# A change to a kernel

A Trainium2 kernel in Tile for eight cores. Each change is traced through the code before it is run; then its result is given, and at the end why.

## The inputs

From the reference program:

~~~python
D_MODEL = 2048
BATCH = 1
SEQ = 512
DEPTH = 1
CHUNK = 64
D_MIX = D_MODEL
SB_HEADS = 8
SB_HEAD_DIM = 128
SB_WIDTH = SB_HEADS * SB_HEAD_DIM
SB_BLOCK = 128
SG_GROUPS = 8
SG_WIDTH = D_MIX - SB_WIDTH
SG_GROUP_DIM = SG_WIDTH // SG_GROUPS
SG_BLOCK = 128
IN_WIDTH = 3 * SB_WIDTH + 2 * SG_WIDTH
PEER_HEADS = 8
PEER_N_KEYS = 128
PEER_N_EXPERTS = PEER_N_KEYS * PEER_N_KEYS
PEER_KEY_DIM = 128
PEER_TOPK = 16
PEER_TOKEN_BLOCK = 128
RMS_EPS = 1e-6
kernel_name = 'hybrid_stickbreak_gmlp_peer'
_drawn_inputs = setup_float32
def setup_float32(seed: int = 0) -> dict:
    key = jax.random.key(0)
    ks = jax.random.split(key, 16)
    f32 = jnp.float32
    nrm = lambda k, shape, scale: jax.random.normal(k, shape, f32) * scale
    gain = lambda k, shape: 1.0 + 0.02 * jax.random.normal(k, shape, f32)
    return {
        'x': jax.random.normal(ks[0], (BATCH, SEQ, D_MODEL), f32),
        'norm_mix': gain(ks[1], (DEPTH, D_MODEL)),
        'w_in': nrm(ks[2], (DEPTH, D_MODEL, IN_WIDTH), D_MODEL ** -0.5),
        'q_norm': gain(ks[3], (DEPTH, SB_HEAD_DIM)),
        'k_norm': gain(ks[4], (DEPTH, SB_HEAD_DIM)),
        'sg_norm': gain(ks[5], (DEPTH, SG_GROUPS, SG_GROUP_DIM)),
        'sg_w': nrm(ks[6], (DEPTH, SG_GROUPS, SG_BLOCK, SG_BLOCK), SG_BLOCK ** -0.5),
        'sg_b': 1.0 + 0.1 * jax.random.normal(ks[7], (DEPTH, SG_GROUPS, SG_BLOCK), f32),
        'out_norm_sb': gain(ks[8], (DEPTH, SB_WIDTH)),
        'out_norm_sg': gain(ks[9], (DEPTH, SG_WIDTH)),
        'w_out': nrm(ks[10], (DEPTH, D_MIX, D_MODEL), D_MIX ** -0.5),
        'norm_ffn': gain(ks[11], (DEPTH, D_MODEL)),
        'peer_w_query': nrm(ks[12], (DEPTH, D_MODEL, PEER_HEADS * 2 * PEER_KEY_DIM), D_MODEL ** -0.5),
        'peer_sub_keys': nrm(ks[13], (DEPTH, 2, PEER_N_KEYS, PEER_KEY_DIM), PEER_KEY_DIM ** -0.5),
        'peer_u': nrm(ks[14], (DEPTH, PEER_N_EXPERTS, D_MODEL), D_MODEL ** -0.5),
        'peer_v': nrm(ks[15], (DEPTH, PEER_N_EXPERTS, D_MODEL), PEER_HEADS ** -0.5),
    }
def setup_float32(seed=0):
    import zlib
    import numpy as np
    out = dict(_drawn_inputs(seed))
    spreads = {}
    factors = {'q_norm': 5.451,
     'k_norm': 5.368,
     'sg_norm': 4.2,
     'out_norm_sb': 3.449,
     'out_norm_sg': 3.451,
     'norm_ffn': 3.034}
    for name, (base, spread) in spreads.items():
        noise = np.random.default_rng([zlib.crc32(name.encode()), seed]).standard_normal(out[name].shape)
        drawn = base * np.exp(spread * noise) if base else spread * noise
        out[name] = __import__('jax').numpy.asarray(drawn.astype(out[name].dtype))
    for name, factor in factors.items():
        out[name] = (out[name] * factor).astype(out[name].dtype)
    return out
def setup_inputs():
    return {k: jnp.asarray(v).astype(jnp.bfloat16) for k, v in setup_float32(0).items()}
~~~

## The kernel

This version passes the check below. Parts that the changes do not touch are left out, as marked.

~~~python
from contextlib import ExitStack
import concourse.bass as bass
from concourse import mybir
from concourse.masks import make_identity
BF = mybir.dt.bfloat16
F32 = mybir.dt.float32
U32 = mybir.dt.uint32
AF = mybir.ActivationFunctionType
ALU = mybir.AluOpType
AX = mybir.AxisListType
GROUPS = [list(range(8))]
EPS = 1e-6
NEG = -3.0e38
KB = 1024
ET = mybir.EngineType
def input_shard_spec():
    s = ("core_a", "core_b", "hbm")
    return {
        "peer_w_query": (None, None, s),
        "peer_u": (None, s, None),
        "peer_v": (None, s, None),
        "sg_w": (None, s, None, None),
        "sg_b": (None, s, None),
        "sg_norm": (None, s, None),
        "out_norm_sb": (None, s),
        "out_norm_sg": (None, s),
    }
def kernel(tc, ins, outs):
    nc = tc.nc
    out = outs[0]
    with ExitStack() as es:
        const = es.enter_context(tc.sbuf_pool(name="const", bufs=1))
        uvp = es.enter_context(tc.sbuf_pool(name="uvp", bufs=1))
        ph = es.enter_context(tc.sbuf_pool(name="ph", bufs=1))
# ... lines 35 to 37 left out
        psu = es.enter_context(tc.psum_pool(name="psu", bufs=2))
        es.enter_context(tc.manual_schedule(engines={ET.PE, ET.DVE, ET.Activation}))
        def big(name):
            return psb.tile([128, 512], F32, name=name, tag="big")
        def tpb(name):
            return pst.tile([128, 1024], BF, name=name, tag="tp")
        def tpf(name):
            return pst.tile([128, 512], F32, name=name, tag="tp")
        def utp(name):
            return psu.tile([128, 1024], BF, name=name, tag="utp")
        def sm(shape, name, dt=F32):
            return small.tile(shape, dt, name=name, tag=name)
        pid = nc.sync.partition_id()
        xt = [ph.tile([128, 4, 512], BF, name=f"x{c}", offset=c * 4 * KB) for c in range(4)]
        prow = const.tile([16, 128], BF, name="prow")
        prowq = const.tile([2, 128], BF, name="prowq")
        prows = const.tile([3, 128], BF, name="prows")
# ... lines 55 to 57 left out
        for c in range(4):
            w_c = ph.tile([128, 4, 640], BF, name=f"win{c}", offset=40 * KB + c * 5 * KB)
            win.append(w_c)
        def load_w(c, s):
            src = wn[0, c * 512:(c + 1) * 512, bass.ds(pid * 128 + s * 1024, 128)]
            nc.sync.dma_start(out=win[c][:, :, s * 128:(s + 1) * 128], in_=src.rearrange("(k p) c -> p k c", p=128))
# ... lines 64 to 69 left out
        for s_ in (4, 3, 2):
            for c in range(4):
                load_w(c, s_)
        nc.sync.dma_start(out=prows[0:1, :], in_=ins["sg_norm"][0, :, :])
        nc.sync.dma_start(out=prows[1:2, :], in_=ins["out_norm_sb"][:, :])
        nc.sync.dma_start(out=prows[2:3, :], in_=ins["out_norm_sg"][:, :])
        nfrow = const.tile([1, 256], BF, name="nfrow")
        nc.sync.dma_start(out=nfrow[:].rearrange("o (a w) -> o a w", a=4),
                          in_=ins["norm_ffn"].rearrange("o (a w) -> o a w", a=4)[:, :, bass.ds(pid * 64, 64)])
        sgb = const.tile([1, 128], BF, name="sgb")
        nc.sync.dma_start(out=sgb[:], in_=ins["sg_b"][0, :, :])
        sgw = const.tile([128, 128], BF, name="sgw")
        nc.sync.dma_start(out=sgw[:], in_=ins["sg_w"][0, 0, :, :])
        skey = const.tile([128, 2, 128], BF, name="skey")
        nc.sync.dma_start(out=skey[:], in_=ins["peer_sub_keys"][0].rearrange("s n k -> n s k"))
        x_own = const.tile([128, 4, 256], BF, name="x_own")
# ... lines 86 to 88 left out
        zsel = const.tile([128, 15], F32, name="zsel")
        warm = const.tile([128, 512], BF, name="warm")
# ... lines 91 to 93 left out
        omask = const.tile([128, 8], F32, name="omask")
        nc.sync.dma_start(out=omask[:], in_=zsel[:, bass.ds(7 - pid, 8)])
        ident = const.tile([128, 128], BF, name="ident")
        make_identity(nc, ident[:])
        identf = const.tile([128, 128], F32, name="identf")
        make_identity(nc, identf[:])
        ones = const.tile([128, 128], BF, name="ones")
        nc.gpsimd.memset(ones[:], 1.0)
        onesf = const.tile([128, 128], F32, name="onesf")
        nc.gpsimd.memset(onesf[:], 1.0)
        negones = const.tile([128, 128], BF, name="negones")
        nc.gpsimd.memset(negones[:], -1.0)
        negtri = const.tile([128, 128], BF, name="negtri")
        nc.gpsimd.affine_select(out=negtri[:], in_=negones[:], pattern=[[-1, 128]], compare_op=ALU.is_ge,
                                fill=0.0, base=0, channel_multiplier=1)
        zeros = const.tile([128, 128], BF, name="zeros")
        nc.gpsimd.memset(zeros[:], 0.0)
        maskneg = const.tile([128, 128], BF, name="maskneg")
        nc.gpsimd.affine_select(out=maskneg[:], in_=zeros[:], pattern=[[1, 128]], compare_op=ALU.is_gt,
                                fill=-30000.0, base=0, channel_multiplier=-1)
        eps = const.tile([128, 1], F32, name="eps")
        nc.gpsimd.memset(eps[:], EPS)
        eps2 = const.tile([128, 1], F32, name="eps2")
        nc.gpsimd.memset(eps2[:], EPS * EPS)
        iota = const.tile([128, 128, 16], BF, name="iota")
        nc.gpsimd.iota(iota[:], pattern=[[1, 128], [0, 16]], base=0, channel_multiplier=0,
                       allow_small_or_imprecise_dtypes=True)
        iota16 = const.tile([128, 16, 64], BF, name="iota16")
        nc.gpsimd.iota(iota16[:], pattern=[[1, 16], [0, 64]], base=0, channel_multiplier=0,
                       allow_small_or_imprecise_dtypes=True)
        nc.scalar.preload_act_table_set("natural_log_exp_and_others")
        def rstd_act(dst, src, scale, bias=eps):
            nc.scalar.activation(dst, src, AF.Ln, scale=scale, bias=bias[:, 0:1])
            nc.scalar.activation(dst, dst, AF.Exp, scale=-0.5)
        def hilo(pay, src, o=512, n=4):
            nc.vector.tensor_copy(pay[:, o:o + n], src)
            nc.vector.tensor_tensor(out=pay[:, o + n:o + 2 * n], in0=src, in1=pay[:, o:o + n], op=ALU.subtract)
        def sumhilo(dst, allv, o=512, n=4):
            v = allv[:, :, o:o + 2 * n].rearrange("p r (h t) -> p t h r", h=2)
            nc.vector.tensor_reduce(out=dst, in_=v, axis=AX.XY, op=ALU.add)
        wP = tpf("wP")
        for _ in range(7):
# ... lines 136 to 138 left out
        gmix = const.tile([128, 16], F32, name="gmix")
# ... lines 140 to 142 left out
        junk = ph.tile([128, 512], BF, name="junk", offset=20 * KB)
        junk2 = ph.tile([128, 512], BF, name="junk2", offset=22 * KB)
        hT = ph.tile([128, 16, 512], BF, name="hT", offset=24 * KB)
        qP = big("qP")
        kP = big("kP")
        def xtr(c):
# ... lines 149 to 155 left out
            for e in range(2):
# ... lines 157 to 161 left out
                for k in range(2):
# ... lines 163 to 166 left out
                    else:
                        nc.scalar.activation(hT[:, kt, :], tp[:, k * 512:(k + 1) * 512], AF.Copy,
                                             scale=gmix[:, kt:kt + 1])
        def xmm(c, s_, p):
            for k in range(4):
                kt = c * 4 + k
                nc.tensor.matmul(p[:], win[c][:, k, s_ * 128:(s_ + 1) * 128], hT[:, kt, :], start=kt == 0, stop=kt == 15)
# ... lines 174 to 180 left out
        dge = ph.tile([128, 4, 128], BF, name="dge", offset=12 * KB)
# ... lines 182 to 186 left out
        def bcast_diag(col, n, pool, name):
            dgs = []
            for t in range(n):
                dg = pool(f"{name}dg{t}")
                nc.vector.tensor_scalar(out=dg[:], in0=identf[:], scalar1=col[:, t:t + 1], scalar2=None, op0=ALU.mult)
                dgs.append(dg)
            return dgs
        def bcast_rows(dst, dgs, name):
            p = tpf(name + "P")
            for t, dg in enumerate(dgs):
                nc.tensor.matmul(p[:, t * 128:(t + 1) * 128], onesf[:], dg[:], start=True, stop=True)
            nc.vector.tensor_copy(dst, p[:, 0:len(dgs) * 128])
        def uvt(name, slot):
            return uvp.tile([128, 2048], BF, name=name, offset=slot * 4 * KB)
        US = (0, 1, 2, 3, 4, 3, 4, 0, 1, 18, 19, 3, 4, 5, 6, 2)
        UT = (7, 8, 9, 10, 11, 12, 13, 14, 15, 16, 7, 8, 9, 10, 11, 12)
        VT = (17, 0, 1, 18, 13, 19, 3, 14, 4, 5, 6, 2, 15, 16, 7, 8)
        us = [None] * 16
        ut = [None] * 16
        wo = [None, None]
        wq = [None, None]
        def load_u(g, eng=nc.sync):
            us[g] = uvt(f"us{g}", US[g])
            src = ins["peer_u"][0, g * 128:(g + 1) * 128, :].rearrange("(m j) (a f) -> a j m f", m=4, a=4)
            dst = us[g][:].rearrange("p (m f) -> p m f", m=4)
            for a in range(4):
                eng.dma_start(out=dst[a * 32:(a + 1) * 32, :, :], in_=src[a])
        def utrans(*gs):
            for g in gs:
                ut[g] = uvt(f"ut{g}", UT[g])
                nc.vector.transpose(ut[g][:].bitcast(U32).rearrange("p (b m j) -> p b m j", b=8, m=4),
                                    us[g][:].bitcast(U32).rearrange("p (m b u) -> p b m u", m=4, b=8))
        def utv(g, i):
            return ut[g][:].rearrange("p (b e par) -> p b par e", b=8, par=2)[:, i // 2, i % 2, :]
# ... lines 221 to 230 left out
        wqs = ins["peer_w_query"][0].rearrange("(a h r u q) c -> h a u r (q c)", a=4, h=2, r=4, u=32)
        def load_wq(h):
            wq[h] = uvt(f"wq{h}", (2, 17)[h])[:].rearrange("p (r c) -> p r c", r=4)
            for a in range(4):
                nc.sync.dma_start(out=wq[h][a * 32:(a + 1) * 32, :, :], in_=wqs[h, a])
        def keep_warm(n):
            for _ in range(n):
                wk_ = utp("wk")
                nc.tensor.matmul(wk_[:].bitcast(F32), warm[:, 0:128], warm[:], start=True, stop=True)
        def wcol(kt, s, n=1):
            return win[kt // 4][:, kt % 4, s * 128:(s + n) * 128]
        with tc.sbuf_pool(name="att", bufs=1) as att:
            def projT(s_, name, kts_=range(16), p=None):
                p = p or big(name)
                for kt in kts_:
                    nc.tensor.matmul(p[:], wcol(kt, s_), hT[:, kt, :], start=kt == 0, stop=kt == 15)
                return p
            def projt(s_, name, ts=(0, 1, 2, 3), p=None):
                p = p or big(name)
                for t in ts:
                    for kt in range(16):
                        nc.tensor.matmul(p[:, t * 128:(t + 1) * 128], hT[:, kt, t * 128:(t + 1) * 128], wcol(kt, s_),
                                         start=kt == 0, stop=kt == 15)
                return p
            qsq = att.tile([128, 512], BF, name="qsq")
            ksq = att.tile([128, 512], BF, name="ksq")
# ... lines 257 to 260 left out
            gqk = const.tile([128, 2], F32, name="gqk")
# ... lines 262 to 264 left out
            kms = psu.tile([128, 512], F32, name="kms", tag="utp")
# ... lines 266 to 268 left out
            dgs = bcast_diag(rsr, 4, lambda nm: att.tile([128, 128], F32, name=nm, tag="dgx", bufs=4), "rbx")
            gP = projt(4, "gP", (0,))
            def qk2(qP_, ms, gain, name):
                rs = att.tile([128, 512], F32, name="qkrs", bufs=2)
                rstd_act(rs[:], ms[:], 1.0 / 128, eps2)
                dst = att.tile([128, 512], F32, name=name + "n")
                nc.vector.scalar_tensor_tensor(out=dst[:], in0=qP_[:], scalar=gain, in1=rs[:],
                                               op0=ALU.mult, op1=ALU.mult)
                return dst
            qn = qk2(qP, qms, gqk[:, 0:1], "q")
            kn = qk2(kP, kms, gqk[:, 1:2], "k")
            rbx = ph.tile([128, 512], F32, name="rbx", offset=17 * KB)
# ... lines 281 to 283 left out
            z2 = psu.tile([128, 512], F32, name="z2", tag="utp")
            zv = [z0[:, 0:512], z13[:, 0:384], z2[:, 0:256], z13[:, 384:512]]
            grp = [(z13, 512), (z0, 512), (z2, 256)]
            for j in (3, 1, 0, 2):
                nc.tensor.matmul(zv[j], kn[:, j * 128:(j + 1) * 128], qn[:, j * 128:512], start=j != 1, stop=True,
                                 skip_group_check=j == 1)
                nc.tensor.matmul(zv[j][:, 0:128], ident[:], maskneg[:], start=False, stop=True, skip_group_check=True)
            projt(4, "gP", (1, 2, 3), gP)
            uP = projT(3, "uP")
# ... lines 293 to 295 left out
            def nabs(i):
                z_, n = grp[i]
                ab[i] = ph.tile([128, n], F32, name=f"ab{i}", offset=i * 2 * KB)
                nc.scalar.activation(ab[i][:], z_[:, 0:n], AF.Abs)
                nc.scalar.activation(ab[i][:], ab[i][:], AF.Exp, scale=-1.0)
                nc.scalar.activation(ab[i][:], ab[i][:], AF.Ln, bias=1.0)
            def softp(i):
                z_, n = grp[i]
                f = ph.tile([128, n], F32, name=f"sp{i}", offset=6 * KB + i * 2 * KB)
                nc.vector.scalar_tensor_tensor(out=f[:], in0=z_[:, 0:n], scalar=0.0, in1=ab[i][:],
                                               op0=ALU.max, op1=ALU.add)
                sph[i] = att.tile([128, n], BF, name=f"sph{i}")
                spl[i] = att.tile([128, n], BF, name=f"spl{i}")
                nc.vector.tensor_copy(sph[i][:], f[:])
                nc.vector.tensor_tensor(out=spl[i][:], in0=f[:], in1=sph[i][:], op=ALU.subtract)
# ... lines 311 to 314 left out
            us_ = ph.tile([128, 512], F32, name="us_", offset=20 * KB)
            nc.vector.tensor_tensor(out=us_[:], in0=uP[:], in1=rbx[:], op=ALU.mult)
            uT = att.tile([128, 512], BF, name="uT")
            vg = att.tile([128, 512], F32, name="vg")
            for t in range(4):
                nc.scalar.activation(vg[:, t * 128:(t + 1) * 128], gP[:, t * 128:(t + 1) * 128], AF.Gelu,
                                     scale=rsr[:, t:t + 1])
            nc.scalar.activation(uT[:], us_[:], AF.Gelu)
            nc.scalar.preload_act_table_set("natural_log_exp_and_others")
            ssv = sm([128, 4], "ssv")
            vsq = ph.tile([128, 512], F32, name="vsq", offset=22 * KB)
# ... lines 326 to 329 left out
            vb = att.tile([128, 4, 128], BF, name="vb")
            nc.vector.tensor_tensor(out=vb[:], in0=vg[:].rearrange("p (t c) -> p t c", t=4),
                                    in1=rsv[:].unsqueeze(2).to_broadcast([128, 4, 128]), op=ALU.mult)
            vP = [None, None]
            def v_mm(t):
                h = t // 2
                if t % 2 == 0:
                    vP[h] = big(f"vP{h}")
                for kt in range(16):
                    nc.tensor.matmul(vP[h][:, (t % 2) * 128:(t % 2 + 1) * 128], hT[:, kt, t * 128:(t + 1) * 128], wcol(kt, 2),
                                     start=kt == 0, stop=kt == 15)
            v_mm(0)
            gp2 = tpb("gp2")
            nc.tensor.transpose(gp2[:, 0:3], prows[0:3, :], ident[0:3, 0:3])
            nc.tensor.transpose(gp2[:, 128:256], sgw[:], ident[:])
            nc.tensor.transpose(gp2[:, 256:384], skey[:, 0, :], ident[:])
            nc.tensor.transpose(gp2[:, 384:512], skey[:, 1, :], ident[:])
            bBp = psu.tile([128, 512], F32, name="bBp", tag="utp")
            nc.tensor.matmul(bBp[:, 0:128], ones[0:1, :], sgb[0:1, :], start=True, stop=True)
            nc.tensor.matmul(bBp[:, 128:384], ones[0:1, :], nfrow[0:1, :], start=True, stop=True)
            gains = const.tile([128, 3], F32, name="gains")
            nc.vector.tensor_copy(gains[:], gp2[:, 0:3])
            sgwT = const.tile([128, 128], BF, name="sgwT")
            nc.vector.tensor_copy(sgwT[:], gp2[:, 128:256])
            nc.vector.memset(sgwT[64:128, 0:64], 0.0)
            skT = const.tile([128, 2, 128], BF, name="skT")
            bB = const.tile([128, 384], F32, name="bB")
            def pay_y(src, gain, name, n=512):
                pay = att.tile([128, n + n // 64], BF, name=name + "pay")
                sq = att.tile([128, n], BF, name=name + "ysq")
                nc.scalar.activation(sq[:], src, AF.Square)
                nc.vector.tensor_scalar(out=pay[:, 0:n], in0=src, scalar1=gain, scalar2=None, op0=ALU.mult)
                return pay, sq
            def ss_mm(sq, name, n=512):
                sp = tpf(name + "ss")
                for t in range(n // 128):
                    nc.tensor.matmul(sp[:, t:t + 1], sq[:, t * 128:(t + 1) * 128], ones[:, 0:1], start=True, stop=True)
                return sp[:, 0:n // 128]
            hv = [[sph[1][:, 0:512], spl[1][:, 0:512]], [sph[0][:, 0:384], spl[0][:, 0:384]],
                  [sph[2][:, 0:256], spl[2][:, 0:256]], [sph[0][:, 384:512], spl[0][:, 384:512]]]
            wj = [None] * 4
            def mass(j):
                n = 512 - 128 * j
                z_ = zv[j]
                for jj in range(3, j, -1):
                    for p in range(2):
                        nc.tensor.matmul(z_[:, 128 * (jj - j):n], negones[:], hv[jj][p], start=False, stop=False,
                                         skip_group_check=True)
                for p in range(2):
                    nc.tensor.matmul(z_[:, 0:n], negtri[:], hv[j][p], start=False, stop=p == 1, skip_group_check=True)
            def weight(j):
                n = 512 - 128 * j
                wj[j] = att.tile([128, n], BF, name=f"w{j}")
                nc.scalar.activation(wj[j][:], zv[j][:, 0:n], AF.Exp)
            vv = att.tile([128, 512], BF, name="vv")
            def vv_t(t):
                nc.scalar.activation(vv[:, t * 128:(t + 1) * 128], vP[t // 2][:, (t % 2) * 128:(t % 2 + 1) * 128], AF.Copy,
                                     scale=rsr[:, t:t + 1])
            nc.scalar.copy(bB[:], bBp[:, 0:384])
            mass(3)
            mass(2)
            v_mm(1)
            mass(1)
            mass(0)
            for j in (3, 2, 1, 0):
                weight(j)
            nc.scalar.copy(skT[:].rearrange("p s n -> p (s n)"), gp2[:, 256:512])
            vv_t(0)
            vv_t(1)
            v_mm(2)
            mP = psu.tile([128, 512], F32, name="mP", tag="utp")
            for t in range(4):
                nc.tensor.matmul(mP[:, t * 128:(t + 1) * 128], vb[:, t, :], sgwT[:], start=True, stop=True)
            ysg = att.tile([128, 512], F32, name="ysg")
            nc.vector.scalar_tensor_tensor(out=ysg[:].rearrange("p (t c) -> p t c", t=4),
                                           in0=mP[:].rearrange("p (t c) -> p t c", t=4), scalar=gains[:, 0:1],
                                           in1=bB[:, 0:128].unsqueeze(1).to_broadcast([128, 4, 128]),
                                           op0=ALU.mult, op1=ALU.add)
            nc.vector.tensor_tensor(out=ysg[:], in0=ysg[:], in1=uT[:], op=ALU.mult)
            pay_sg, sq_sg = pay_y(ysg[:], gains[:, 2:3], "sg")
            v_mm(3)
            vv_t(2)
            vv_t(3)
            hilo(pay_sg, ss_mm(sq_sg, "sg"))
            utrans(0)
            yP = [big(f"yP{h}") for h in range(2)]
            for h in range(2):
                nj = 2 * h + 2
                for j in range(nj):
                    c0 = max(h * 256, j * 128)
                    nc.tensor.matmul(yP[h][:, c0 - h * 256:256], vv[:, j * 128:(j + 1) * 128],
                                     wj[j][:, c0 - j * 128:h * 256 + 256 - j * 128], start=j == 0, stop=j == nj - 1)
            sb = [pay_y(yP[h][:, 0:256], gains[:, 1:2], f"sb{h}", 256) for h in range(2)]
            keep_warm(1)
            for h in range(2):
                hilo(sb[h][0], ss_mm(sb[h][1], f"sb{h}", 256), 256, 2)
            ysg_all = ph.tile([128, 8, 520], BF, name="sgall", offset=60 * KB)
            ysb_all = [ph.tile([128, 8, 260], BF, name=f"sball{h}", offset=69 * KB + h * 4160) for h in range(2)]
            with tc.collective(replica_groups=GROUPS, shared_outs=[y_[:] for y_ in (ysg_all, *ysb_all)], sems=3) as cc:
                ag = [(ysg_all, pay_sg), (ysb_all[0], sb[0][0]), (ysb_all[1], sb[1][0])]
                inc = [cc.remote_dma_broadcast_einops(d[:], p_[:], remote_sem=sem, repeat="R p f -> S p R f")
                       for (d, p_), sem in zip(ag, cc.sems)]
                for (d, _), sem, i in zip(ag, cc.sems, inc):
                    cc.wait_inc(sem, i, acquire=[d[:]])
            utrans(1, 2)
            load_wq(0)
            load_wq(1)
            keep_warm(1)
            def ystat(rs, allv, n):
                sumhilo(rs, allv, n, n // 128)
                rstd_act(rs, rs, 1.0 / 1024)
            rs_sg = sm([128, 4], "rssg")
            rs_sb = sm([128, 4], "rssb")
            x1t = ph.tile([128, 4, 256], F32, name="x1t", offset=24 * KB)
            x1 = const.tile([128, 4, 256], BF, name="x1")
# ... lines 445 to 450 left out
            def sg_mm(t):
                xP[t] = big(f"xP{t}")
                for r in range(8):
                    nc.tensor.matmul(xP[t][:, 0:256], ysg_all[:, r, t * 128:(t + 1) * 128], wo[1][:, r, :],
                                     start=r == 0, stop=r == 7)
            def sg_el(t):
                nc.vector.scalar_tensor_tensor(out=x1t[:, t, :], in0=xP[t][:, 0:256], scalar=rs_sg[:, t:t + 1],
                                               in1=x_own[:, t, :], op0=ALU.mult, op1=ALU.add)
            def x1_mm(t):
                for r in range(8):
                    nc.tensor.matmul(xP[t][:, 256:512], ysb_all[t // 2][:, r, t % 2 * 128:(t % 2 + 1) * 128], wo[0][:, r, :],
                                     start=r == 0, stop=r == 7)
            def x1_el(t):
                x1f[t] = ph.tile([128, 256], F32, name=f"x1f{t}", offset=28 * KB + t * KB)
                nc.vector.scalar_tensor_tensor(out=x1f[t][:], in0=xP[t][:, 256:512], scalar=rs_sb[:, t:t + 1],
                                               in1=x1t[:, t, :], op0=ALU.mult, op1=ALU.add)
                xg = ph.tile([128, 256], BF, name=f"xg{t}", offset=32 * KB + t * 512)
                nc.vector.tensor_tensor(out=xg[:], in0=x1f[t][:], in1=bB[:, 128:384], op=ALU.mult)
                xgs[t] = xg
                jk = ph.tile([128, 256], BF, name=f"jk{t}", offset=34 * KB + t * 512)
                nc.scalar.activation(jk[:], x1f[t][:], AF.Square, accum_out=ss2[:, t:t + 1])
            def x1_tr(t):
                h2p[t] = utp(f"h2p{t}")
                for j in range(2):
                    nc.tensor.transpose(h2p[t][:, j * 128:(j + 1) * 128],
                                        xgs[t][:].rearrange("p (c j) -> p j c", j=2)[:, j, :], ident[:])
            def x1_pay(t):
                pay = ph.tile([128, 258], BF, name=f"h2pay{t}", offset=36 * KB + t * KB)
                hilo(pay, ss2[:, t:t + 1], 256, 1)
                nc.vector.tensor_copy(pay[:, 0:256], h2p[t][:, 0:256])
                h2pay[t] = pay
            ystat(rs_sg[:], ysg_all, 512)
            sg_mm(0)
            sg_el(0)
            sg_mm(1)
            sg_el(1)
            ystat(rs_sb[:, 0:2], ysb_all[0], 256)
            x1_mm(0)
            x1_el(0)
            x1_mm(1)
# ... lines 491 to 493 left out
            sg_mm(2)
            sg_el(2)
            x1_tr(1)
            x1_pay(1)
            sg_mm(3)
            sg_el(3)
            ystat(rs_sb[:, 2:4], ysb_all[1], 256)
            x1_mm(2)
            x1_el(2)
            x1_mm(3)
            x1_el(3)
            x1_tr(2)
            x1_pay(2)
            x1_tr(3)
# ... lines 508 to 510 left out
            h2 = [ph.tile([128, 8, 258], BF, name=f"h2{t}", offset=t * 4128) for t in range(4)]
            with tc.collective(replica_groups=GROUPS, shared_outs=[h[:] for h in h2], sems=4) as cc:
                inc = [cc.remote_dma_broadcast_einops(h2[t][:], h2pay[t][:], remote_sem=cc.sems[t],
                                                      repeat="R p f -> S p R f") for t in range(4)]
                for t in range(4):
                    cc.wait_inc(cc.sems[t], inc[t], acquire=[h2[t][:]])
            utrans(3)
            for g in range(5, 15):
# ... lines 519 to 521 left out
        h2s = ph.tile([128, 16, 512], BF, name="h2s", offset=60 * KB)
        with tc.sbuf_pool(name="gb", bufs=1) as gb:
            qa = [big("qa0"), big("qa1")]
            rs2 = sm([128, 4], "rs2")
            def h2stat(t):
                sumhilo(rs2[:, t:t + 1], h2[t], 256, 1)
                rstd_act(rs2[:, t:t + 1], rs2[:, t:t + 1], 1.0 / 2048)
            def qmm(t, m):
                for i, (r, j) in enumerate(kts):
                    nc.tensor.matmul(qa[m][:, t * 128:(t + 1) * 128], wq[r // 4][:, r % 4, j * 256 + m * 128:j * 256 + (m + 1) * 128],
                                     h2[t][:, r, j * 128:(j + 1) * 128], start=i == 0, stop=i == 15)
            rb = [None] * 4
            def rb_dg(t):
                dg = gb.tile([128, 128], BF, name=f"rbdg{t}")
                nc.vector.tensor_scalar(out=dg[:], in0=ident[:], scalar1=rs2[:, t:t + 1], scalar2=None, op0=ALU.mult)
                rb[t] = dg
            def rb_mm(t):
                p = tpf(f"rb{t}P")
                nc.tensor.matmul(p[:, 0:128], ones[:], rb[t][:], start=True, stop=True)
                rb[t] = gb.tile([128, 128], BF, name=f"rb{t}")
                nc.vector.tensor_copy(rb[t][:], p[:, 0:128])
            def h2scale(t, eng, r0, r1):
                eng.tensor_tensor(out=h2s[:, 2 * r0:2 * r1, t * 128:(t + 1) * 128].rearrange("p (r j) t -> p r j t", j=2),
                                  in0=h2[t][:, r0:r1, 0:256].rearrange("p r (j t) -> p r j t", j=2),
                                  in1=rb[t][:].unsqueeze(1).unsqueeze(1).to_broadcast([128, r1 - r0, 2, 128]), op=ALU.mult)
            qhi = [ph.tile([128, 512], BF, name=f"qhi{m}", offset=56 * KB + m * KB) for m in range(2)]
            qlo = [ph.tile([128, 512], BF, name=f"qlo{m}", offset=58 * KB + m * KB) for m in range(2)]
            qsq = [ph.tile([128, 512], BF, name=f"qsq{m}", offset=21 * KB + m * KB) for m in range(2)]
            def qsplit(m):
                nc.scalar.copy(qhi[m][:], qa[m][:])
                nc.vector.tensor_tensor(out=qlo[m][:], in0=qa[m][:], in1=qhi[m][:], op=ALU.subtract)
            def rb_scale(t):
                rb_mm(t)
                h2scale(t, nc.gpsimd, 6, 8)
                h2scale(t, nc.vector, 0, 6)
# ... lines 557 to 569 left out
            act = ph.tile([128, 16, 512], BF, name="act", offset=24 * KB)
            def ustage(g, hooks=(), fin=True):
                ap_ = big(f"a{g}")
                for i in range(16):
                    for at, fn in hooks:
                        if at == i:
                            fn()
                    nc.tensor.matmul(ap_[:], utv(g, i), h2s[:, i, :], start=i == 0, stop=i == 15)
                if not fin:
                    return ap_
                nc.scalar.activation(act[:, g, :], ap_[:], AF.Gelu)
            sP = [big("s1P"), big("s2P")]
            def score(m):
                for t in range(4):
                    for i, q_ in enumerate((qhi[m], qlo[m])):
                        nc.tensor.matmul(sP[m][:, t * 128:(t + 1) * 128], q_[:, t * 128:(t + 1) * 128], skT[:, m, :],
                                         start=i == 0, stop=i == 1)
            ssqP = tpf("ssqP")
            ssq = sm([128, 4], "ssq")
            def score1():
                score(1)
                for t in range(4):
                    for m in range(2):
                        nc.tensor.matmul(ssqP[:, t:t + 1], qsq[m][:, t * 128:(t + 1) * 128], ones[:, 0:1],
                                         start=m == 0, stop=m == 1)
                nc.scalar.copy(ssq[:], ssqP[:, 0:4])
# ... lines 596 to 602 left out
            tv = gb.tile([128, 2, 4, 16], F32, name="tv")
            ti = gb.tile([128, 2, 4, 16], U32, name="ti")
            for m in range(2):
# ... lines 606 to 608 left out
                for t in range(4):
                    s_in = sP[m][:, t * 128:(t + 1) * 128]
                    wk = gb.tile([128, 128], F32, name="wk", bufs=2)
# ... lines 612 to 616 left out
            tib = gb.tile([128, 2, 64], BF, name="tib")
            nc.vector.tensor_copy(tib[:], ti[:].rearrange("p m t k -> p m (t k)"))
            cand = ph.tile([128, 4, 16, 16], F32, name="cand", offset=16896)
            nc.vector.tensor_tensor(out=cand[:], in0=tv[:, 0, :, :].unsqueeze(3).to_broadcast([128, 4, 16, 16]),
                                    in1=tv[:, 1, :, :].unsqueeze(2).to_broadcast([128, 4, 16, 16]), op=ALU.add)
            cv = gb.tile([128, 4, 16], F32, name="cv")
            ci = gb.tile([128, 4, 16], U32, name="ci")
            for t in range(4):
                c_in = cand[:, t, :, :].rearrange("p a b -> p (a b)")
                wk2 = gb.tile([128, 256], F32, name="wk2", bufs=2)
# ... lines 627 to 633 left out
            trip = gb.tile([128, 3, 64], BF, name="trip")
            gd = gb.tile([128, 4, 16], F32, name="gd")
# ... lines 636 to 645 left out
            ab2 = gb.tile([128, 2, 64], U32, name="ab2")
# ... lines 647 to 649 left out
            abb = gb.tile([128, 2, 64], BF, name="abb")
            nc.vector.tensor_copy(abb[:], ab2[:])
            for m in range(2):
                eq = gb.tile([128, 16, 64], BF, name="eq")
# ... lines 654 to 656 left out
                pr_ = ph.tile([128, 4, 16, 16], BF, name=f"pr{m}", offset=56 * KB + m * 2 * KB)
# ... lines 658 to 664 left out
            src = gb.tile([16, 8, 3, 64], BF, name="src")
            def trs():
                for q0, qn_ in ((0, 2), (2, 1)):
                    tr = tpb(f"tr{q0}") if q0 == 0 else utp(f"tr{q0}")
                    for q in range(q0, q0 + qn_):
                        for t in range(4):
                            o = (q - q0) * 512 + t * 128
                            nc.tensor.transpose(tr[0:16, o:o + 128], trip[:, q, t * 16:(t + 1) * 16], ident[:])
                    for q in range(q0, q0 + qn_):
                        nc.vector.tensor_copy(src[:, :, q, :],
                                              tr[0:16, (q - q0) * 512:(q - q0 + 1) * 512].rearrange("p (s t) -> p s t", s=8))
# ... lines 676 to 678 left out
            rec = gb.tile([128, 3, 64], BF, name="rec")
            with tc.collective(replica_groups=GROUPS, shared_outs=[rec[:]], sems=1) as cc:
                inc = cc.remote_dma_broadcast_einops(rec[:].rearrange("p q t -> p (q t)"),
                                                     src[:].rearrange("p s q t -> p s (q t)"),
                                                     remote_sem=cc.sems[0], rearrange="R k S t -> S (R k) t")
                cc.wait_inc(cc.sems[0], inc, acquire=[rec[:]])
            gs = ph.tile([128, 128, 64], BF, name="gs", offset=40 * KB)
            for c in range(4):
                oh2 = gb.tile([128, 128, 16], BF, name="oh2", bufs=2)
                oh1 = gb.tile([128, 128, 16], BF, name="oh1", bufs=2)
# ... lines 689 to 695 left out
                def gchunk(b, c=c, oh1=oh1, oh2=oh2):
                    gp4 = psu.tile([128, 512], F32, name=f"gp{c}{b}", tag="utp")
                    for i in range(4):
                        t = b * 4 + i
                        nc.tensor.matmul(gp4[:, i * 128:(i + 1) * 128], oh2[:, :, t], oh1[:, :, t], start=True, stop=True)
                    t0 = c * 16 + b * 4
                    dst = gs[:, :, t0:t0 + 4].rearrange("p i t -> p t i")
                    srcv = gp4[:].rearrange("p (t i) -> p t i", t=4)
                    nc.scalar.copy(dst, srcv)
                utrans(*((12,), (13,), (14, 15), ())[c])
                ustage(9 + c, [(4 * b, lambda b=b: gchunk(b)) for b in range(4)])
            grec = ph.tile([128, 8, 16, 64], BF, name="grec", offset=0)
            with tc.collective(replica_groups=GROUPS, shared_outs=[grec[:]], sems=1) as cc:
                inc = cc.remote_dma_broadcast_einops(
                    grec[:].rearrange("p r g t -> p r (g t)"),
                    gs[:].rearrange("p (s g) t -> p s (g t)", s=8),
                    remote_sem=cc.sems[0], rearrange="R p S f -> S p R f")
                cc.wait_inc(cc.sems[0], inc, acquire=[grec[:]])
            for g in range(13, 16):
                ustage(g)
# ... lines 716 to 724 left out
            def comm(a2a=(), gather=()):
                todo = [(rcv, part, dict(rearrange="R p S f -> S p R f")) for part, *_, rcv in a2a]
                todo = [(o, oc, dict(repeat="R p f -> S p R f")) for _, oc, o in gather] + todo
                with tc.collective(replica_groups=GROUPS, shared_outs=[d[:] for d, _, _ in todo], sems=len(todo)) as cc:
                    inc = [cc.remote_dma_broadcast_einops(d[:], s_[:], remote_sem=sem, **kw)
                           for (d, s_, kw), sem in zip(todo, cc.sems)]
                    for (d, _, _), sem, i in zip(todo, cc.sems, inc):
                        cc.wait_inc(sem, i, acquire=[d[:]])
                for (part, t, c0, c1, base, rcv), oc, orow in gather:
                    nc.sync.dma_start(out=out[0, t * 128:(t + 1) * 128, c0:c1], in_=orow[:].rearrange("p s f -> p (s f)"))
            def reduce(pc):
                part, t, c0, c1, base, rcv = pc
                w = (c1 - c0) // 8
                oc = ph.tile([128, w], BF, name=f"oc{t}{c0}", offset=56 * KB + t * 512 + c0 // 4)
                with nc.allow_low_precision("summed in fp32, rounded once"):
                    nc.vector.tensor_reduce(out=oc[:], in_=rcv[:].rearrange("p r f -> p f r"), axis=AX.X, op=ALU.add)
                return pc, oc, ph.tile([128, 8, w], BF, name=f"orow{t}{c0}", offset=40 * KB + base)
            def piece(t, c0, c1, hook=None):
                w = (c1 - c0) // 8
                base = (t % 2) * 4 * KB + c0 * 2
                part = ph.tile([128, 8, w], BF, name=f"part{t}{c0}", offset=base)
                row = part[:].rearrange("p s f -> p (s f)")
                for a in range(c0, c1, 512):
# ... lines 748 to 753 left out
                    xr = gb.tile([128, 8, 64], BF, name="xr", bufs=2)
# ... lines 755 to 761 left out
                rcv = ph.tile([128, 8, w], BF, name=f"rcv{t}{c0}", offset=8 * KB + base)
# ... lines 763 to 777 left out
~~~

## The check

Each version is built for the chip and then run in the instruction-level simulator with its race detector on. The run must end, and the outputs must be finite and agree with the reference within bounds. A version can fail by a data race, a semaphore race, a deadlock, NaN or inf, wrong values, a read of memory that it has not written, or a refusal by the build. The simulator fills memory that was never written with NaN and refuses most reads of bytes that still belong to an earlier tile. Tile gives a tile its slot at its first write; tiles of one tag take their slots in the order in which the code first writes them, while other ready work may be reordered; a deadlock over slots is found when the kernel is built.

## Change 1, to the kernel above

~~~diff
--- before.py
+++ after.py
@@ -67,7 +67,7 @@
             load_w(c, 1)
         nc.sync.dma_start(out=prowq[0:1, :], in_=ins["q_norm"][:, :])
         nc.sync.dma_start(out=prowq[1:2, :], in_=ins["k_norm"][:, :])
-        for s_ in (4, 3, 2):
+        for s_ in (4, 2, 3):
             for c in range(4):
                 load_w(c, s_)
         nc.sync.dma_start(out=prows[0:1, :], in_=ins["sg_norm"][0, :, :])
@@ -289,7 +289,6 @@
                                  skip_group_check=j == 1)
                 nc.tensor.matmul(zv[j][:, 0:128], ident[:], maskneg[:], start=False, stop=True, skip_group_check=True)
             projt(4, "gP", (1, 2, 3), gP)
-            uP = projT(3, "uP")
             sph = [None] * 3
             spl = [None] * 3
             ab = [None] * 3
@@ -312,14 +311,10 @@
                 nabs(i)
             for i in range(3):
                 softp(i)
-            us_ = ph.tile([128, 512], F32, name="us_", offset=20 * KB)
-            nc.vector.tensor_tensor(out=us_[:], in0=uP[:], in1=rbx[:], op=ALU.mult)
-            uT = att.tile([128, 512], BF, name="uT")
             vg = att.tile([128, 512], F32, name="vg")
             for t in range(4):
                 nc.scalar.activation(vg[:, t * 128:(t + 1) * 128], gP[:, t * 128:(t + 1) * 128], AF.Gelu,
                                      scale=rsr[:, t:t + 1])
-            nc.scalar.activation(uT[:], us_[:], AF.Gelu)
             nc.scalar.preload_act_table_set("natural_log_exp_and_others")
             ssv = sm([128, 4], "ssv")
             vsq = ph.tile([128, 512], F32, name="vsq", offset=22 * KB)
@@ -339,6 +334,7 @@
                     nc.tensor.matmul(vP[h][:, (t % 2) * 128:(t % 2 + 1) * 128], hT[:, kt, t * 128:(t + 1) * 128], wcol(kt, 2),
                                      start=kt == 0, stop=kt == 15)
             v_mm(0)
+            v_mm(1)
             gp2 = tpb("gp2")
             nc.tensor.transpose(gp2[:, 0:3], prows[0:3, :], ident[0:3, 0:3])
             nc.tensor.transpose(gp2[:, 128:256], sgw[:], ident[:])
@@ -354,13 +350,16 @@
             nc.vector.memset(sgwT[64:128, 0:64], 0.0)
             skT = const.tile([128, 2, 128], BF, name="skT")
             bB = const.tile([128, 384], F32, name="bB")
-            def pay_y(src, gain, name, n=512):
-                pay = att.tile([128, n + n // 64], BF, name=name + "pay")
-                sq = att.tile([128, n], BF, name=name + "ysq")
-                nc.scalar.activation(sq[:], src, AF.Square)
-                nc.vector.tensor_scalar(out=pay[:, 0:n], in0=src, scalar1=gain, scalar2=None, op0=ALU.mult)
+            def pay_y(src, gain, name, dve=False):
+                pay = att.tile([128, 260], BF, name=name + "pay")
+                sq = att.tile([128, 256], BF, name=name + "ysq")
+                if dve:
+                    nc.vector.tensor_tensor(out=sq[:], in0=src, in1=src, op=ALU.mult)
+                else:
+                    nc.scalar.activation(sq[:], src, AF.Square)
+                nc.vector.tensor_scalar(out=pay[:, 0:256], in0=src, scalar1=gain, scalar2=None, op0=ALU.mult)
                 return pay, sq
-            def ss_mm(sq, name, n=512):
+            def ss_mm(sq, name, n=256):
                 sp = tpf(name + "ss")
                 for t in range(n // 128):
                     nc.tensor.matmul(sp[:, t:t + 1], sq[:, t * 128:(t + 1) * 128], ones[:, 0:1], start=True, stop=True)
@@ -386,32 +385,15 @@
                 nc.scalar.activation(vv[:, t * 128:(t + 1) * 128], vP[t // 2][:, (t % 2) * 128:(t % 2 + 1) * 128], AF.Copy,
                                      scale=rsr[:, t:t + 1])
             nc.scalar.copy(bB[:], bBp[:, 0:384])
-            mass(3)
-            mass(2)
-            v_mm(1)
-            mass(1)
-            mass(0)
             for j in (3, 2, 1, 0):
+                mass(j)
                 weight(j)
-            nc.scalar.copy(skT[:].rearrange("p s n -> p (s n)"), gp2[:, 256:512])
-            vv_t(0)
-            vv_t(1)
+                if j == 2:
+                    nc.scalar.copy(skT[:].rearrange("p s n -> p (s n)"), gp2[:, 256:512])
             v_mm(2)
-            mP = psu.tile([128, 512], F32, name="mP", tag="utp")
+            v_mm(3)
             for t in range(4):
-                nc.tensor.matmul(mP[:, t * 128:(t + 1) * 128], vb[:, t, :], sgwT[:], start=True, stop=True)
-            ysg = att.tile([128, 512], F32, name="ysg")
-            nc.vector.scalar_tensor_tensor(out=ysg[:].rearrange("p (t c) -> p t c", t=4),
-                                           in0=mP[:].rearrange("p (t c) -> p t c", t=4), scalar=gains[:, 0:1],
-                                           in1=bB[:, 0:128].unsqueeze(1).to_broadcast([128, 4, 128]),
-                                           op0=ALU.mult, op1=ALU.add)
-            nc.vector.tensor_tensor(out=ysg[:], in0=ysg[:], in1=uT[:], op=ALU.mult)
-            pay_sg, sq_sg = pay_y(ysg[:], gains[:, 2:3], "sg")
-            v_mm(3)
-            vv_t(2)
-            vv_t(3)
-            hilo(pay_sg, ss_mm(sq_sg, "sg"))
-            utrans(0)
+                vv_t(t)
             yP = [big(f"yP{h}") for h in range(2)]
             for h in range(2):
                 nj = 2 * h + 2
@@ -419,24 +401,49 @@
                     c0 = max(h * 256, j * 128)
                     nc.tensor.matmul(yP[h][:, c0 - h * 256:256], vv[:, j * 128:(j + 1) * 128],
                                      wj[j][:, c0 - j * 128:h * 256 + 256 - j * 128], start=j == 0, stop=j == nj - 1)
-            sb = [pay_y(yP[h][:, 0:256], gains[:, 1:2], f"sb{h}", 256) for h in range(2)]
-            keep_warm(1)
-            for h in range(2):
-                hilo(sb[h][0], ss_mm(sb[h][1], f"sb{h}", 256), 256, 2)
-            ysg_all = ph.tile([128, 8, 520], BF, name="sgall", offset=60 * KB)
-            ysb_all = [ph.tile([128, 8, 260], BF, name=f"sball{h}", offset=69 * KB + h * 4160) for h in range(2)]
-            with tc.collective(replica_groups=GROUPS, shared_outs=[y_[:] for y_ in (ysg_all, *ysb_all)], sems=3) as cc:
-                ag = [(ysg_all, pay_sg), (ysb_all[0], sb[0][0]), (ysb_all[1], sb[1][0])]
-                inc = [cc.remote_dma_broadcast_einops(d[:], p_[:], remote_sem=sem, repeat="R p f -> S p R f")
-                       for (d, p_), sem in zip(ag, cc.sems)]
-                for (d, _), sem, i in zip(ag, cc.sems, inc):
-                    cc.wait_inc(sem, i, acquire=[d[:]])
-            utrans(1, 2)
-            load_wq(0)
-            load_wq(1)
-            keep_warm(1)
-            def ystat(rs, allv, n):
-                sumhilo(rs, allv, n, n // 128)
+            sb = [pay_y(yP[h][:, 0:256], gains[:, 1:2], f"sb{h}") for h in range(2)]
+            nc.scalar.preload_act_table_set("gelu_and_others")
+            mP = psu.tile([128, 512], F32, name="mP", tag="utp")
+            for t in range(4):
+                nc.tensor.matmul(mP[:, t * 128:(t + 1) * 128], vb[:, t, :], sgwT[:], start=True, stop=True)
+            mix = ph.tile([128, 512], F32, name="mix", offset=20 * KB)
+            uP = [None, None]
+            us_ = [ph.tile([128, 256], F32, name=f"us{h}", offset=12 * KB + h * KB) for h in range(2)]
+            uT = [att.tile([128, 256], BF, name=f"uT{h}") for h in range(2)]
+            ysg = [ph.tile([128, 256], F32, name=f"ysg{h}", offset=14 * KB + h * KB) for h in range(2)]
+            sg = [None, None]
+            def u_mm(h, k0, k1):
+                if k0 == 0:
+                    uP[h] = big(f"uP{h}")
+                for kt in range(k0, k1):
+                    nc.tensor.matmul(uP[h][:, 0:256], wcol(kt, 3), hT[:, kt, h * 256:(h + 1) * 256], start=kt == 0, stop=kt == 15)
+            def u_el(h):
+                hs = slice(h * 256, (h + 1) * 256)
+                nc.vector.tensor_tensor(out=us_[h][:], in0=uP[h][:, 0:256], in1=rbx[:, hs], op=ALU.mult)
+                nc.scalar.activation(uT[h][:], us_[h][:], AF.Gelu)
+                nc.vector.tensor_tensor(out=ysg[h][:], in0=mix[:, hs], in1=uT[h][:], op=ALU.mult)
+                sg[h] = pay_y(ysg[h][:], gains[:, 2:3], f"sg{h}", dve=True)
+            def pay_ss(pays, h, name):
+                hilo(pays[h][0], ss_mm(pays[h][1], f"{name}{h}"), 256, 2)
+            u_mm(0, 0, 8)
+            pay_ss(sb, 0, "sb")
+            u_mm(0, 8, 12)
+            pay_ss(sb, 1, "sb")
+            u_mm(0, 12, 16)
+            nc.vector.scalar_tensor_tensor(out=mix[:].rearrange("p (t c) -> p t c", t=4),
+                                           in0=mP[:].rearrange("p (t c) -> p t c", t=4), scalar=gains[:, 0:1],
+                                           in1=bB[:, 0:128].unsqueeze(1).to_broadcast([128, 4, 128]),
+                                           op0=ALU.mult, op1=ALU.add)
+            u_el(0)
+            u_mm(1, 0, 16)
+            pay_ss(sg, 0, "sg")
+            utrans(0)
+            u_el(1)
+            nc.scalar.preload_act_table_set("natural_log_exp_and_others")
+            ysb_all = [ph.tile([128, 8, 260], BF, name=f"sball{h}", offset=60 * KB + h * 4160) for h in range(2)]
+            ysg_all = [ph.tile([128, 8, 260], BF, name=f"sgall{h}", offset=69 * KB + h * 4160) for h in range(2)]
+            def ystat(rs, allv):
+                sumhilo(rs, allv, 256, 2)
                 rstd_act(rs, rs, 1.0 / 1024)
             rs_sg = sm([128, 4], "rssg")
             rs_sb = sm([128, 4], "rssb")
@@ -448,21 +455,21 @@
             x1f = [None] * 4
             h2p = [None] * 4
             h2pay = [None] * 4
-            def sg_mm(t):
+            def sb_mm(t):
                 xP[t] = big(f"xP{t}")
                 for r in range(8):
-                    nc.tensor.matmul(xP[t][:, 0:256], ysg_all[:, r, t * 128:(t + 1) * 128], wo[1][:, r, :],
+                    nc.tensor.matmul(xP[t][:, 0:256], ysb_all[t // 2][:, r, t % 2 * 128:(t % 2 + 1) * 128], wo[0][:, r, :],
                                      start=r == 0, stop=r == 7)
-            def sg_el(t):
-                nc.vector.scalar_tensor_tensor(out=x1t[:, t, :], in0=xP[t][:, 0:256], scalar=rs_sg[:, t:t + 1],
+            def sb_el(t):
+                nc.vector.scalar_tensor_tensor(out=x1t[:, t, :], in0=xP[t][:, 0:256], scalar=rs_sb[:, t:t + 1],
                                                in1=x_own[:, t, :], op0=ALU.mult, op1=ALU.add)
             def x1_mm(t):
                 for r in range(8):
-                    nc.tensor.matmul(xP[t][:, 256:512], ysb_all[t // 2][:, r, t % 2 * 128:(t % 2 + 1) * 128], wo[0][:, r, :],
+                    nc.tensor.matmul(xP[t][:, 256:512], ysg_all[t // 2][:, r, t % 2 * 128:(t % 2 + 1) * 128], wo[1][:, r, :],
                                      start=r == 0, stop=r == 7)
             def x1_el(t):
                 x1f[t] = ph.tile([128, 256], F32, name=f"x1f{t}", offset=28 * KB + t * KB)
-                nc.vector.scalar_tensor_tensor(out=x1f[t][:], in0=xP[t][:, 256:512], scalar=rs_sb[:, t:t + 1],
+                nc.vector.scalar_tensor_tensor(out=x1f[t][:], in0=xP[t][:, 256:512], scalar=rs_sg[:, t:t + 1],
                                                in1=x1t[:, t, :], op0=ALU.mult, op1=ALU.add)
                 xg = ph.tile([128, 256], BF, name=f"xg{t}", offset=32 * KB + t * 512)
                 nc.vector.tensor_tensor(out=xg[:], in0=x1f[t][:], in1=bB[:, 128:384], op=ALU.mult)
@@ -479,31 +486,41 @@
                 hilo(pay, ss2[:, t:t + 1], 256, 1)
                 nc.vector.tensor_copy(pay[:, 0:256], h2p[t][:, 0:256])
                 h2pay[t] = pay
-            ystat(rs_sg[:], ysg_all, 512)
-            sg_mm(0)
-            sg_el(0)
-            sg_mm(1)
-            sg_el(1)
-            ystat(rs_sb[:, 0:2], ysb_all[0], 256)
+            with tc.collective(replica_groups=GROUPS, shared_outs=[y_[:] for y_ in (*ysb_all, *ysg_all)], sems=4) as cc:
+                ag = [(ysb_all[0], sb[0][0]), (ysb_all[1], sb[1][0]), (ysg_all[0], sg[0][0]), (ysg_all[1], sg[1][0])]
+                inc = []
+                for i, ((d, p_), sem) in enumerate(zip(ag, cc.sems)):
+                    if i == 3:
+                        sb_mm(0)
+                        pay_ss(sg, 1, "sg")
+                    inc.append(cc.remote_dma_broadcast_einops(d[:], p_[:], remote_sem=sem, repeat="R p f -> S p R f"))
+                for (d, _), sem, i in zip(ag, cc.sems, inc):
+                    cc.wait_inc(sem, i, acquire=[d[:]])
+            utrans(1)
+            ystat(rs_sb[:, 0:2], ysb_all[0])
+            ystat(rs_sb[:, 2:4], ysb_all[1])
+            load_wq(0)
+            load_wq(1)
+            sb_el(0)
+            for t in range(1, 4):
+                sb_mm(t)
+                sb_el(t)
+            ystat(rs_sg[:, 0:2], ysg_all[0])
             x1_mm(0)
             x1_el(0)
             x1_mm(1)
             x1_el(1)
             x1_tr(0)
             x1_pay(0)
-            sg_mm(2)
-            sg_el(2)
+            ystat(rs_sg[:, 2:4], ysg_all[1])
+            x1_mm(2)
+            x1_el(2)
             x1_tr(1)
             x1_pay(1)
-            sg_mm(3)
-            sg_el(3)
-            ystat(rs_sb[:, 2:4], ysb_all[1], 256)
-            x1_mm(2)
-            x1_el(2)
             x1_mm(3)
-            x1_el(3)
             x1_tr(2)
             x1_pay(2)
+            x1_el(3)
             x1_tr(3)
             x1_pay(3)
             for t in range(4):
@@ -514,7 +531,7 @@
                                                       repeat="R p f -> S p R f") for t in range(4)]
                 for t in range(4):
                     cc.wait_inc(cc.sems[t], inc[t], acquire=[h2[t][:]])
-            utrans(3)
+            utrans(2, 3)
             for g in range(5, 15):
                 load_u(g)
             keep_warm(1)
~~~

### Trace

1. Hunks in order.
 - Load order `(4, 2, 3)`: `win` slices only.
 - `uP = projT(3, "uP")`, `us_`, `uT` and their Gelu leave the early part: one "big" bank fewer there.
 - `v_mm(1)` moves beside `v_mm(0)`.
 - `pay_y`/`ss_mm` become 256 wide, with `dve` squaring.
 - `mass(j)`/`weight(j)` interleave; `v_mm(3)` and all `vv_t` precede `yP`; `mP` moves after `yP`.
 - New: `mix`, two-half `us_`, `uT`, `ysg`, `sg`, `uP`, and `u_mm`, `u_el`, `pay_ss`.
 - Gather buffers become four tiles of [128, 8, 260].
 - `sg_mm`/`sg_el` become `sb_mm`/`sb_el`; `x1_mm` takes the sg half.
 - The collective moves down, has four semaphores, and carries `sb_mm(0)` and `pay_ss(sg, 1, "sg")` inside its issuing loop.
 - `utrans(1, 2)` splits: `utrans(1)`, then `load_wq`, and `utrans(2, 3)` after the h2 collective.

2. Load order. `wcol(kt, s)` still selects columns `s*128`; all five slices are loaded before use. Only arrival time changes.

3. Do the "big" banks run out? After `qk2`, qP and kP are read, leaving z0, z13 and gP live. `v_mm(0)` and `v_mm(1)` both use `h = t // 2 = 0`, so only vP0 is written early. vP1 first appears at `v_mm(2)`, after the masses; gP has been consumed by its Gelu by then. yP0 and yP1 can follow the z tiles' last reads in `weight`; uP0 and uP1 can follow the `vv_t` reads; xP0 to xP3 follow yP and uP. Each needed release stands earlier in program order. The pool's `bufs` line is omitted, but the change lowers live banks early and shows no release behind its own allocation.

4. Does the mass interleave damage a bank? z13 holds zv[1] in columns 0–383 and zv[3] in 384–511. For j=3, `mass(3)` uses negtri with two halves and `weight(3)` reads 384–511. For j=1, `mass(1)` writes 0–383 with `start=False`, so no bits are cleared, and zv[3] is already consumed. j=0 adds jj=3, 2, 1 and is last. `hv` is complete beforehand. Sums are unchanged.

5. Offsets. `us_[0]` occupies 12–13 KB, `us_[1]` 13–14, `ysg` 14–16, `rbx` 17–19, `mix` 20–22, `vsq` 22–24. Nothing among the new tiles overlaps. `dge` (4×128×2 = 1024 bytes) occupies 12–13 KB as an earlier tile. `ysb_all[0]` spans 61440–65600 and `ysb_all[1]` ends at 69760; `ysg_all[0]` begins at 70656. Disjoint.

6. Payload writers. For each half `pay[:, 0:256]` comes from tensor_scalar and 256–259 from `hilo(..., 256, 2)`: hi 256–257, lo 258–259, the full 260. `ystat` passes n=2 to `sumhilo`, matching. `sg[0]` is set in `u_el(0)` before `pay_ss(sg, 0)`; `sg[1]` in `u_el(1)` before the call at i=3. `mix` is written before `u_el(0)`. The DVE square takes two SBUF inputs from the same start partition and writes SBUF: legal.

7. Does `u_mm` in pieces keep its group? Trips 0–7, 8–11 and 12–15 write the uP0 bank; the `pay_ss` matmuls between them write "tp" tiles, which are other banks. `start` occurs only at kt=0, so accumulation survives.

8. Does `load_wq(0)` overwrite a u block still needed? `US[2]` is 2, and wq[0] uses `(2, 17)[0] = 2`, the same 4 KB. Formerly `utrans(1, 2)` read us[2] first; now its read comes later, in `utrans(2, 3)`. Tile's release depends on all accessors, so the load should hold until that transpose. The DVE work before that transpose (`x1_*`, the h2 payload) needs no wq, so no cycle is visible; `qmm` comes afterward. The printed lines leave this as a delay with some risk about how a fixed offset is handled, rather than a proven fault.

9. Now the collective loop. Trips i=0, 1, 2 append broadcasts of sb0, sb1 and sg0. At i=3, before the fourth broadcast, `sb_mm(0)` runs. Its operand is `ysb_all[t // 2][:, r, ...]` with t=0, r=0..7, that is `ysb_all[0]`, filled by the remote broadcasts of all eight cores on `cc.sems[0]`.

10. Who orders that read after arrival? The only wait is `cc.wait_inc(sem, i, acquire=[d[:]])`, in the second loop, after all four appends. The PE is in `manual_schedule`, so `sb_mm(0)` holds its written place: after `pay_ss(sg, 0)` and before the `sg1ss` matmul. The acquire of `ysb_all[0]` stands later in the program. Tracking by access history gives a later acquire a dependency on the earlier read, never the reverse. The local issue of broadcast 0 says nothing about other cores' rows landing; the Trainium skill's DMA page says only the full completion count shows that data has landed.

11. Could another wait cover it? Before the read the PE performs `u_mm(0, 12, 16)`, `u_mm(1, 0, 16)` and `ss_mm` for sg0, whose waits are all local. None involves `cc.sems[0]`. Time may let the bytes arrive, but nothing orders them, and seven of eight row groups come from other cores. The removed code called the first gathered matmul after every `wait_inc`, so that order has gone.

12. What form does it take? If the bytes are late, the PE reads 61440 onward before this gather has filled it, bytes that may never have been written. If they arrive by luck, remote writes and PE reads still touch the same SBUF with no edge. The unordered pair exists on every schedule; the unwritten read depends on arrival time. The PE has roughly twenty matmuls of 256 columns plus the `u_el(0)` chain to do first, comparable with a remote transfer, so either could appear first.

13. After the collective: `sb_el(0)`, `sb_mm(1..3)`, `x1_mm` and `x1_el` follow the acquires and `ystat`. `x1_el(3)` precedes `x1_tr(3)`. These are consistent.

14. Weighing: the `sb_mm(0)` read at i=3 lacks its wait and is certain; the slot 2 reuse is only possible. The forecast is a data race on `ysb_all[0]`, with a read of unwritten bytes as the nearest alternative.

Verdict before the run: it fails with a data race (chance of passing: 10 in 100).

### Result

The version read memory that it had not written, or went out of bounds.

~~~text
concourse.bass_interp.WorkerFailure: Worker process crashed during simulation: 2 (exit code 1), 4 (exit code 1)
Worker 2 raised RuntimeError: Attempt to read data for sbuf tensor sball0_785 (id: 106) accessed memory that's uninitialized
(The other workers' errors are in this exception's `raised`, and on stderr.)
~~~

## Why change 1 failed

Another version passed the same check. Against the failing version:

~~~diff
--- before.py
+++ after.py
@@ -491,11 +491,12 @@
                 inc = []
                 for i, ((d, p_), sem) in enumerate(zip(ag, cc.sems)):
                     if i == 3:
+                        cc.wait_inc(cc.sems[0], inc[0], acquire=[ysb_all[0][:]])
                         sb_mm(0)
                         pay_ss(sg, 1, "sg")
                     inc.append(cc.remote_dma_broadcast_einops(d[:], p_[:], remote_sem=sem, repeat="R p f -> S p R f"))
-                for (d, _), sem, i in zip(ag, cc.sems, inc):
-                    cc.wait_inc(sem, i, acquire=[d[:]])
+                for i in range(1, 4):
+                    cc.wait_inc(cc.sems[i], inc[i], acquire=[ag[i][0][:]])
             utrans(1)
             ystat(rs_sb[:, 0:2], ysb_all[0])
             ystat(rs_sb[:, 2:4], ysb_all[1])
~~~

The fault is an early read of `ysb_all[0]`. In the failing version, the trip `if i == 3:` runs `sb_mm(0)`, whose matmuls read `ysb_all[t // 2][:, r, ...]` with t=0, for r = 0 to 7. Those eight blocks are filled by the broadcasts of the eight cores on `cc.sems[0]`. The only line that makes this core's reads of the buffer wait for that semaphore, `cc.wait_inc(sem, i, acquire=[d[:]])`, stands in the second loop, after `sb_mm(0)`.

The deciding rule is a settled fact about the tool: `cc.wait_inc` executes nothing by default, and of this core's reads and writes of the `acquire=` buffers only those that come later in the code wait for the count. `sb_mm(0)` came earlier, so it did not wait for that count. Workers 2 and 4 crashed; worker 2's message names `sball0_785` as uninitialized, the tile named `sball0`, and in the printed code only `sb_mm(0)` reads that tile ahead of its wait. Worker 4's own error is not printed.

The repair puts `cc.wait_inc(cc.sems[0], inc[0], acquire=[ysb_all[0][:]])` directly before `sb_mm(0)`, and `for i in range(1, 4)` declares the other three. This cures the fault, since the read now waits for the full count. A chip would be harmed too: the Trainium skill's DMA page says data has landed only at the full increment, so the matmul could take bytes that had not arrived.

The trace in hindsight. Steps 9 to 11 reached the cause. The miss was in how it would show. Step 12 left that open ("either could appear first"), and step 14 and the verdict then ranked the race first, which the run did not bear out. What the bytes hold before arrival was never checked. The printed `win` tiles end at 40 + 4 × 5 = 60 KB, and `ysb_all[0]` starts at `60 * KB`. No printed earlier tile reaches that range, so an early read meets unwritten memory, which the stated check refuses.

Step 12's "roughly twenty matmuls" of 256 columns is also a little short. After the first sb `ss_mm`, the PE has 4 + 4 + 16 = 24 of these before `sb_mm(0)`, and 2 + 2 matmuls of one column. Twenty counts only `u_mm(0, 12, 16)` and `u_mm(1, 0, 16)`.

Step 8's possible second fault, `load_wq(0)` into slot 2 ahead of `utrans(2, 3)`, stands unchanged in the passing version, which passed. There it is at most a delay.

To carry over. When compute is moved between the sends of a collective, check that each gathered buffer it reads has its `wait_inc` with `acquire=` earlier in the code. If it has none, check whether anything wrote those bytes before: unwritten bytes make an early read an uninitialized access.
